# A change to a kernel

A Trainium2 kernel in raw Bass. Each change is traced through the code before it is run; then its result is given, and at the end why.

## The inputs

From the reference program:

~~~python
D_MODEL = 1024
BATCH = 1
SEQ = 1024
DEPTH = 1
DEC_BATCH = 8
DEC_SEQ = 4
PAST_LEN = 8192
PAGE_SIZE = 128
N_META = 16
CHUNK = 64
EPS = 1e-6
SSM_EXPAND = 2
D_INNER = SSM_EXPAND * D_MODEL
SSM_HEAD_DIM = 64
SSM_HEADS = D_INNER // SSM_HEAD_DIM
SSM_GROUPS = 4
SSM_STATE = 128
SSM_CONV = 4
SSM_XBC = D_INNER + 2 * SSM_GROUPS * SSM_STATE
GDN_HEADS = 8
GDN_DK = 128
GDN_DV = 128
GDN_CONV = 4
GDN_QKV = GDN_HEADS * (2 * GDN_DK + GDN_DV)
D_FF = 2816
FFN_CONV = 3
IN_SIZES = (D_INNER, SSM_XBC, SSM_HEADS, GDN_QKV, GDN_HEADS, GDN_HEADS, GDN_HEADS * GDN_DV, D_MODEL, D_MODEL)
IN_DIM = sum(IN_SIZES)
kernel_name = "hybrid_ssd_gdn_convffn_meta_step"
~~~

The reference program's inputs, by name, type and shape:

~~~text
x_prompt: float32 [1, 1024, 1024]
x_sample: float32 [8, 4, 1024]
state_ssm: float32 [1, 8, 32, 64, 128]
state_ssm_conv: float32 [1, 8, 3, 3072]
state_gdn: float32 [1, 8, 8, 128, 128]
state_gdn_conv: float32 [1, 8, 3, 3072]
state_ffn_conv: float32 [1, 8, 2, 2816]
meta_tokens: float32 [16, 1024]
norm_mix_w: float32 [1, 1024]
w_in: float32 [1, 1024, 11312]
ssm_conv_w: float32 [1, 4, 3072]
ssm_conv_b: float32 [1, 3072]
ssm_dt_bias: float32 [1, 32]
ssm_a_log: float32 [1, 32]
ssm_d: float32 [1, 32]
ssm_norm_w: float32 [1, 2048]
gdn_conv_w: float32 [1, 4, 3072]
gdn_dt_bias: float32 [1, 8]
gdn_a_log: float32 [1, 8]
gdn_norm_w: float32 [1, 128]
w_ssm_out: float32 [1, 2048, 1024]
w_gdn_out: float32 [1, 1024, 1024]
w_o: float32 [1, 1024, 1024]
norm_ffn_w: float32 [1, 1024]
w_up: float32 [1, 1024, 5632]
ffn_conv_w: float32 [1, 3, 2816]
ffn_conv_b: float32 [1, 2816]
w_down: float32 [1, 2816, 1024]
norm_f_w: float32 [1024]
~~~

## The kernel

This version passes the check below. Parts that the changes do not touch are left out, as marked.

~~~python
from contextlib import ExitStack, contextmanager
import numpy as np
import concourse.bass as bass
from concourse import mybir
ALU = mybir.AluOpType
ACT = mybir.ActivationFunctionType
AX = mybir.AxisListType.X
F32 = mybir.dt.float32
F32R = mybir.dt.float32r
BF16 = mybir.dt.bfloat16
P = 128
DM = 1024
KD = DM // P
META, SEQ, NB, NT = 16, 1024, 8, 4
TP = META + SEQ
TS = NB * NT
# ... lines 17 to 19 left out
HS, PS, G = 32, 64, 4
HPG = HS // G
HG = 8
# ... lines 23 to 31 left out
NCOL = ((0, 368), (368, 352), (720, 352))
# ... lines 33 to 41 left out
        self.sem, self.per = nc.alloc_semaphore(name), per
# ... lines 43 to 72 left out
def norm_phase(nc, tag, x, w_in, ones, hi=None, lo=None, out=None, x_in=None, con=None, masks=None, w_first=None, w_parts=None, spare=None):
    with phase(nc) as ctx:
        sb = allocator(ctx, nc)
        CN = NCOL[0][1]
# ... lines 77 to 208 left out
def project_phase(nc, d, hi, lo, scratch, sums, first, sel, tab, con, w, whi0, wlo0, O, new, late_out):
# ... lines 210 to 212 left out
    with phase(nc) as ctx:
# ... lines 214 to 241 left out
        consts_in = Loads(nc, "p_consts_in", 1, 3)
        stored = Loads(nc, "p_stored", 2, primed=16)
        def pair(name, per=1):
# ... lines 245 to 587 left out
def scan_phase(nc, d, tab, con, scratch, mixed, sums, chunk0, late_out, scan_out):
# ... lines 589 to 593 left out
    XG, ZG = HPG * PS, NHB * P
    tag = "scan"
    with phase(nc) as ctx:
# ... lines 597 to 603 left out
        vn, res, on = kbn, sqr, sqr
# ... lines 605 to 609 left out
        ss, rs, lg, be = buf("ss", [P, 3, HG]), buf("rs", [P, 2, 2, HG]), buf("lg", [P, 3, HG]), buf("os", [P, 5, HG])
# ... lines 611 to 617 left out
        S = buf("S", [P, 1, HG, P])
# ... lines 619 to 622 left out
        def both(which, pair, l, m=c):
# ... lines 624 to 640 left out
        A, B, E_ = (0, 1), (2, 3), (4, 5, 6, 7)
        PAIR = B + A
# ... lines 643 to 652 left out
        consts_in = Loads(nc, f"{tag}_consts_in", 1, 3)
        state_out = Loads(nc, f"{tag}_S_out", 1)
        h_out = Loads(nc, f"{tag}_h_out", 1)
        next_in = Loads(nc, f"{tag}_next_in", 1, 6)
# ... lines 657 to 664 left out
        m_x, m_B, m_CB, m_sseg, m_in, m_inter, m_h, m_z, m_yT = (
# ... lines 666 to 671 left out
        a_B, a_cb, a_sdec, a_ysq, a_yln, a_yrs, a_x, a_yn = (E("a_B"), E("a_cb"), E("a_sdec", 8), E("a_ysq", 4), E("a_yln"),
                                                        E("a_yrs"), E("a_x", 4), E("a_yn", 4))
        v_vb, v_ss, v_kn, v_kbn, v_AT, v_qk, v_T, v_TTn = (
# ... lines 675 to 679 left out
        v_xdt, v_wg, v_y1, v_tmp, v_y2, v_h0, v_h1, v_yz, v_ys = (
# ... lines 681 to 744 left out
        def _(pe):
# ... lines 746 to 764 left out
            def body(t, u, r, first, last):
# ... lines 766 to 780 left out
                def ssd_inter(g):
                    if g:
                        pe.wait_ge(v_yz.sem, v_yz.at(r, g))
                        pe.wait_ge(v_h1.sem, v_h1.ahead(r))
                    else:
                        pe.wait_ge(v_xdt.sem, v_xdt.at(r))
                        pe.wait_ge(a_x.sem, a_x.at(r))
                        pe.wait_ge(v_h1.sem, v_h1.ahead(r))
                    ins = pe.matmul(ps[0:c, E_[3], :], ch[:, 20 + g, :], h[:, g * HPG:(g + 1) * HPG, :].rearrange(
                        "p h v -> p (h v)"), start=True, stop=True)
                    ins.then_inc(m_inter.sem, 1)
# ... lines 792 to 882 left out
                for l in range(nl):
# ... lines 884 to 903 left out
                    if l == 4 and not last:
                        pe.wait_ge(v_h1.sem, v_h1.at(r))
                        q_sizes(r + 1)
                    for pair in range(4):
                        bk = PAIR[pair]
# ... lines 909 to 931 left out
                def with_state(bk, hb, plain):
                    for n in range(NHB):
                        hd = NHB * hb + n
                        ins = pe.matmul(ps[0:c, bk, n * P:(n + 1) * P], plain(hd),
                                        S[:, 0, hd, :], start=True, stop=True)
                    return ins
                for hb in range(2):
                    pe.wait_ge(v_TTn.sem, v_TTn.at(r, 4 * (nl - 1) + hb + 1))
                    with_state(B[hb], hb, lambda n: kT[:, n, :]).then_inc(m_KS.sem, 1)
# ... lines 941 to 945 left out
                for hb in range(2):
                    with_state(B[hb], hb, lambda n: ch[:, 24 + n, :]).then_inc(m_QS.sem, 1)
# ... lines 948 to 955 left out
                for g in range(G):
# ... lines 957 to 959 left out
                    if g == 2:
                        pe.wait_ge(v_h1.sem, v_h1.at(r))
# ... lines 962 to 976 left out
        def _(act):
# ... lines 978 to 1009 left out
            def body(t, u, r, first, last):
                ch = cd[u]
                def copy4(out, bk, ev, w):
                    act.activation(out, bank(bk, NHB, w)[0:out.shape[0]], ACT.Copy).then_inc(ev.sem, 1)
# ... lines 1014 to 1019 left out
                for hb in range(2):
                    act.wait_ge(m_seg.sem, m_seg.at(r, hb + 1))
                    act.wait_ge(v_qk.sem, v_qk.ahead(r))
                    act.activation(upper(hb), halves(bank(A[hb], NHB, c)[0:c]), ACT.Exp).then_inc(a_dec.sem, 1)
                for g in range(G):
                    act.wait_ge(v_xdt.sem, v_xdt.at(r, g + 1))
                    act.wait_ge(m_yT.sem, m_yT.ahead(r))
                    act.activation(y[0:c, g * HPG:(g + 1) * HPG, :], bank(E_[g], HPG, PS)[0:c], ACT.Copy).then_inc(a_x.sem, 1)
# ... lines 1028 to 1113 left out
        def _(dve):
            prime(dve, eps_set, sel_copied, v_wg, v_tmp, v_y1, v_h0, v_y2, v_h1, v_yz, v_xdt, v_vb, v_ss,
                  v_kn, v_kbn, v_AT, v_C, v_D1, v_D2, v_qk, v_T, v_TTn, v_res, v_o1, v_S0, v_o2,
                  v_S1, v_rq, v_oqs, v_oq, v_oss, v_ys, v_yg)
            dve.memset(eps[:, :], EPS).then_inc(eps_set.sem, 1)
            def heads(hb):
                return slice(NHB * hb, NHB * hb + NHB)
            def kq_sizes(r):
# ... lines 1122 to 1124 left out
                dve.tensor_reduce(ss[0:c, 0, :], sqr[0:c, :, :], AX, ALU.add).then_inc(v_ss.sem, 1)
# ... lines 1126 to 1131 left out
            def mean_square(r):
                dve.wait_ge(a_osq.sem, a_osq.at(r))
                dve.tensor_reduce(be[0:c, 1, :], sqr[0:c, :, :], AX, ALU.add).then_inc(v_oss.sem, 1)
# ... lines 1135 to 1148 left out
            def body(t, u, r, first, last):
# ... lines 1150 to 1163 left out
                def ssd_inter_scale(g):
                    dve.wait_ge(m_inter.sem, m_inter.at(r, g + 1))
# ... lines 1166 to 1171 left out
                def ssd_inside_add(g):
                    dve.wait_ge(m_in.sem, m_in.at(r, g + 1))
                    dve.wait_ge(p_y0.sem, p_y0.at(r, g + 1))
                    dve.tensor_tensor(group(y, g), group(y, g), bank(E_[2], HPG, PS)[0:c], ALU.add).then_inc(v_y1.sem, 1)
# ... lines 1176 to 1179 left out
                def ssd_inter_add(g):
                    dve.wait_ge(v_y1.sem, v_y1.at(r, g + 1))
                    dve.wait_ge(v_tmp.sem, v_tmp.at(r, g + 1))
                    dve.tensor_tensor(group(y, g), group(y, g), tmp[0:c, :].rearrange("p (h v) -> p h v", v=PS),
                                              ALU.add).then_inc(v_y2.sem, 1)
                def ssd_state_add(g):
# ... lines 1186 to 1188 left out
                    dve.tensor_tensor(hv, hv, ps[:, E_[2], :], ALU.add).then_inc(v_h1.sem, 1)
# ... lines 1190 to 1204 left out
                for hb in range(2):
                    dve.wait_ge(m_v.sem, m_v.at(r, hb + 1))
                    dve.tensor_tensor(vb[0:c, heads(hb), :], bank(B[hb], NHB, P)[0:c],
                                              bcast(beta[:, heads(hb)], P), ALU.mult).then_inc(v_vb.sem, 1)
# ... lines 1209 to 1213 left out
                for hb in range(2):
# ... lines 1215 to 1218 left out
                    dve.tensor_tensor(AT[0:c, heads(hb), :], bank(B[hb], NHB, c)[0:c], dec[0:c, hb, 0:4, :],
                                              ALU.mult).then_inc(v_AT.sem, 1)
                for hb in range(2):
                    both_heads = AT[0:c, 4 * hb:4 * hb + 2, :]
                    dve.wait_ge(v_AT.sem, v_AT.at(r, hb + 1))
                    dve.tensor_tensor(both_heads, both_heads, AT[0:c, 4 * hb + 2:4 * hb + 4, :], ALU.add).then_inc(v_C.sem, 1)
                for hb in range(2):
                    dve.wait_ge(m_QK.sem, m_QK.at(r, hb + 1))
                    dve.tensor_tensor(halves(qkT[0:c, heads(hb), :]), halves(bank(A[hb], NHB, c)[0:c]), upper(hb),
                                              ALU.mult).then_inc(v_qk.sem, 1)
# ... lines 1229 to 1276 left out
                for hb in range(2):
# ... lines 1278 to 1280 left out
                    for n in range(NHB):
                        hd = NHB * hb + n
                        dve.scalar_tensor_tensor(
                            out=res[0:c, hd, :], in0=bank(B[hb], NHB, P)[0:c, n, :],
                            scalar=tab["nBE"][0:c, bass.ds(t, 1), hd:hd + 1], in1=vb[0:c, hd, :],
                            op0=ALU.mult, op1=ALU.add).then_inc(v_res.sem, 1)
                dve.wait_ge(v_res.sem, v_res.at(r))
                for hb in range(2):
                    dve.wait_ge(m_QS.sem, m_QS.at(r, hb + 1))
                    dve.tensor_tensor(o[0:c, heads(hb), :], bank(B[hb], NHB, P)[0:c],
                                              bcast(at("E", t)[:, HS + NHB * hb:HS + NHB * hb + NHB], P), ALU.mult).then_inc(v_o1.sem, 1)
                dve.tensor_tensor(S[:, 0, :, :], S[:, 0, :, :], bcast(decay(t, HS, H)[:, 0, :], P), ALU.mult).then_inc(v_S0.sem, 1)
                dve.wait_ge(v_o1.sem, v_o1.at(r))
                for hb in range(2):
                    dve.wait_ge(m_AV.sem, m_AV.at(r, hb + 1))
                    dve.tensor_tensor(o[0:c, heads(hb), :], o[0:c, heads(hb), :], bank(A[hb], NHB, P)[0:c],
                                              ALU.add).then_inc(v_o2.sem, 1)
                dve.wait_ge(v_S0.sem, v_S0.at(r))
                for hb in range(2):
                    dve.wait_ge(m_SU.sem, m_SU.at(r, hb + 1))
                    dve.tensor_tensor(S[:, 0, heads(hb), :], S[:, 0, heads(hb), :], bank(B[hb], NHB, P),
                                              ALU.add).then_inc(v_S1.sem, 1)
# ... lines 1303 to 1312 left out
            dve.wait_ge(consts_in.sems[0], consts_in.at(0))
# ... lines 1314 to 1319 left out
        def _(pool):
            prime(pool, zeroed, p_y0, p_mat, p_wx, p_kw)
            for tile in (D[:, :, :, :, :], S[:, :, :, :], h[:, :, :]):
                pool.memset(tile, 0.0).then_inc(zeroed.sem, 1)
            pool.wait_ge(consts_in.sems[0], consts_in.at(0))
            def body(t, u, r, first, last):
# ... lines 1326 to 1340 left out
                for g in range(G):
# ... lines 1342 to 1345 left out
                    pool.wait_ge(a_x.sem, a_x.at(r, g + 1))
# ... lines 1347 to 1353 left out
def run_phase(nc, d, tab, con, mixed, place, states_out, scan_out):
    c, HB, XG = TS, HG // 2, HPG * PS
    RING, HALF = 5, NB // 2
# ... lines 1357 to 1359 left out
    masked = free[:, 0:NB * HG * c].rearrange("p (b h i) -> p b h i", b=NB, h=HB)
# ... lines 1361 to 1368 left out
    with phase(nc) as ctx:
# ... lines 1370 to 1372 left out
        S = buf("S", [P, NB, HG, P])
        kraw, sqr, vb, kbn = (buf(n, [P, HG, P]) for n in ("kraw", "sqr", "vb", "kbn"))
        kn = words(place)[:, NSCAN * C:NSCAN * C + HG * P].rearrange("p (h k) -> p h k", k=P)
        o, vn, res, on = kraw, kbn, sqr, sqr
        qsq, kT, kbT, AT, qkT = (buf(n, [P, HG, c]) for n in ("qsq", "kT", "kbT", "AT", "qkT"))
        dec = buf("dec", [P, 2, 6, c])
        D, X, TL = buf("D", [P, 2, 2, HB, c]), buf("X", [P, HB, c]), buf("TL", [P, HB, c])
        mat = buf("mat", [P, 2, HB, c])
        ss, rs, lg, be = buf("ss", [P, 3, HG]), buf("rs", [P, 2, HG]), buf("lg", [P, 3, HG]), buf("os", [P, 5, HG])
# ... lines 1382 to 1390 left out
        h, kwm = buf("h", [P, RING, HALF, XG]), buf("kwm", [P, 2, HG, P], F32R)
        ps = ctx.enter_context(nc.psum_tensor("run_ps", [P, 8, 512], F32))
        A, B, E_ = (0, 1), (2, 3), (4, 5, 6, 7)
        PAIR = B + A
        def sem(name):
            return nc.alloc_semaphore(f"run_{name}")
# ... lines 1397 to 1400 left out
        def heads(hb):
            return slice(HB * hb, HB * hb + HB)
# ... lines 1403 to 1406 left out
        def blocks(which, pair):
            t = D[0:c, which, 0, pair, 0:c]
            return bass.AP(tensor=t.tensor, offset=t.offset, ap=[list(t.ap[0]), [4, c // 4], [HB * c + 2, 2], [1, 2]])
        def columns(which, hb):
            t = D[0:c, which, 0, 2 * hb, 0:c]
            return bass.AP(tensor=t.tensor, offset=t.offset, ap=[list(t.ap[0]), [c, 2], [2, c // 2], [HB * c + 1, 2]])
# ... lines 1413 to 1418 left out
            return ap.rearrange("p m (b t) -> p b m t", t=NT)
        def hv(g, pair):
            unit = 2 * g + pair // 2
# ... lines 1422 to 1428 stand in the diff
        m_kT, m_kbT, m_G, m_QK, m_KQ, m_T, m_X, m_dTT, m_VN, m_AV, m_kr, m_vr = (
            sem(n) for n in ("m_kT", "m_kbT", "m_G", "m_QK", "m_KQ", "m_T", "m_X", "m_dTT", "m_VN", "m_AV", "m_kr", "m_vr"))
        m_inter, m_in, m_z, m_h, m_oT, m_SU, m_yT = (sem(n) for n in ("m_inter", "m_in", "m_z", "m_h", "m_oT", "m_SU", "m_yT"))
        a_id, a_k, a_qsq, a_ksq, a_ln, a_rs, a_dec, a_x, a_decL, a_B, a_cb = (
            sem(n) for n in ("a_id", "a_k", "a_qsq", "a_ksq", "a_ln", "a_rs", "a_dec", "a_x", "a_decL", "a_B", "a_cb"))
# ... lines 1434 to 1437 left out
        v_rep, v_tab, v_ss, v_kss, v_kn, v_xdt, v_B, v_cm, v_kq, v_kr, v_vr, v_kbn, v_vb = (
            sem(n) for n in ("v_rep", "v_tab", "v_ss", "v_kss", "v_kn", "v_xdt", "v_B", "v_cm", "v_kq", "v_kr", "v_vr", "v_kbn", "v_vb"))
        v_AT, v_C, v_qk, v_wx, v_D1, v_D2, v_wg, v_o1, v_T, v_TTn, v_res = (
            sem(n) for n in ("v_AT", "v_C", "v_qk", "v_wx", "v_D1", "v_D2", "v_wg", "v_o1", "v_T", "v_TTn", "v_res"))
        v_tmp, v_y1, v_y2, v_yz, v_o2, v_h0, v_h1, v_rq, v_oss, v_oqs, v_oms = (
            sem(n) for n in ("v_tmp", "v_y1", "v_y2", "v_yz", "v_o2", "v_h0", "v_h1", "v_rq", "v_oss", "v_oqs", "v_oms"))
# ... lines 1444 to 1447 left out
        def _(sp):
            def unit(state, j):
                return state[HALF * (j % 2):HALF * (j % 2) + HALF, :, j // 2 * XG:(j // 2 + 1) * XG].rearrange("b p n -> p b n")
            def load_h(j):
                sp.dma_start(h[:, j % RING, :, :], unit(d["ssm_old"], j)).then_inc(h_in[j % RING], 16)
# ... lines 1453 to 1462 stand in the diff
                    sp.wait_ge(m_KQ, 2)
                    sp.wait_ge(m_inter, G)
                    sp.wait_ge(p_kw, 1)
                    sp.dma_start(place[:, 2, :, :], mixed[0:KD, :, 0:NCOL[0][1]].rearrange("k p n -> p k n")).then_inc(next_in, 16)
                sp.wait_ge(v_h1, 2 * (j + 1))
                sp.dma_start(unit(d["ssm_new"][1:], j), h[:, j % RING, :, :]).then_inc(h_out[j % RING], 16)
                if j + RING < 2 * G:
                    sp.wait_ge(h_out[j], 16)
                    load_h(j + RING)
            sp.wait_ge(v_yg, 1)
            sp.wait_ge(v_ys, 2)
            sp.dma_start(mixed[:, :, TP:T].rearrange("m p n -> p m n"), REST[:, G + 3 * HG:, :]).then_inc(mixed_out, 16)
            for b in range(0, NB, 2):
                sp.wait_ge(v_S1, b + 2)
                sp.dma_start(d["gdn_new"][1 + b:3 + b].rearrange("b p n -> p b n"),
                             S[:, b:b + 2, :, :].rearrange("p b h v -> p b (h v)")).then_inc(states_out, 16)
            for n in range(RING):
                sp.wait_ge(h_out[n], 32 if n + RING < 2 * G else 16)
            sp.wait_ge(mixed_out, 16)
            sp.wait_ge(next_in, 16)
        @block.tensor
        def _(pe):
            ident = con["ident"]
            def turn(bk, tiles):
                for n in range(4):
                    ins = pe.transpose(ps[0:c, bk, n * P:(n + 1) * P], tiles[:, n, :], ident[:, :])
                return ins
            def turn_rep(bk, tile):
                for n in range(4):
                    ins = pe.transpose(ps[:, bk, n * P:(n + 1) * P], REP[:, tile + n, :, :].rearrange("p a i -> p (a i)"), ident[:, :])
                return ins
            def decays(bk, first, hidden):
                pe.matmul(ps[0:c, bk, 0:4 * c], tab["naccT"][0:3 * H + 3, TP:T], first, start=True, stop=False)
                return pe.matmul(ps[0:c, bk, 0:4 * c], con["identb"][0:c, 0:c], hidden[0:c, 0:4 * c], start=False, stop=True)
            def of(head):
                return sel[0:3 * H + 3, head:head + 4, 0:c]
            def four(bk, hb, w, lhs, rhs):
                for n in range(HB):
# ... lines 1501 to 1508 stand in the diff
                return ins
            def ssd_decays(g):
                for half in range(2):
# ... lines 1512 to 1515 left out
            def fourfold(banks, source):
                for n in range(2):
                    ins = pe.matmul(ps[:, banks[n], :], rep[0:c, :, :].rearrange("p a i -> p (a i)"),
                                    source[0:c, heads(n), :].rearrange("p h k -> p (h k)"), start=True, stop=True)
                return ins
            def ssd_inter(g):
                for half in range(2):
                    j = 2 * g + half
                    pe.wait_ge(h_in[j % RING], 16 * (j // RING + 1))
                    for b in range(HALF):
                        ins = pe.matmul(ps[0:c, E_[3], :], cm[:, HALF * half + b, g, :], h[:, j % RING, b, :],
                                        start=(half == 0 and b == 0), stop=(half == 1 and b == HALF - 1))
                ins.then_inc(m_inter, 1)
            def ssd_inside(g):
                pe.wait_ge(v_wg, g + 1)
                for n in range(HPG):
# ... lines 1532 to 1541 stand in the diff
                    for m in range(2):
                        pe.matmul(ps[:, (B, A)[pair % 2][m], :], bm[:, 2 * pair + m, :], wxs[:, g % 2, :],
                                  start=True, stop=True).then_inc(m_h, 1)
            for hb in range(2):
                turn(E_[hb], k[:, heads(hb), :]).then_inc(m_k, 1)
# ... lines 1547 to 1551 left out
            for hb in range(2):
                decays(A[hb], of(HS + HB * hb), con["late_s"]).then_inc(m_seg, 1)
# ... lines 1554 to 1557 left out
            for hb in range(2):
                turn(B[hb], v[:, heads(hb), :]).then_inc(m_v, 1)
# ... lines 1560 to 1571 left out
            pe.wait_ge(a_x, 1)
            turn_rep(E_[0], 16).then_inc(m_B, 1)
            pe.wait_ge(a_x, 2)
# ... lines 1575 to 1579 left out
            for hb in range(2):
                transpose_bank(pe, ps[:, A[hb], :], [kn[0:c, HB * hb + n, :] for n in range(HB)], c, ident).then_inc(m_kT, 1)
            pe.wait_ge(v_kbn, 1)
            for hb in range(2):
                pe.wait_ge(v_vb, hb + 1)
                transpose_bank(pe, ps[:, B[hb], :], [kbn[0:c, HB * hb + n, :] for n in range(HB)], c, ident).then_inc(m_kbT, 1)
            for hb in range(2):
                pe.wait_ge(a_kT, hb + 1)
                pe.wait_ge(a_kbT, hb + 1)
# ... lines 1589 to 1615 stand in the diff
                pe.matmul(ps[0:c, PAIR[pair], P:P + c // 2], TL[0:c, pair, :], late(X[0:c, pair, :]), start=True, stop=True)
                pe.matmul(ps[0:c, PAIR[pair], 2 * P:2 * P + c // 2], X[0:c, pair, :], late(D[0:c, 1, 1, pair, :]),
                          start=True, stop=True).then_inc(m_dTT, 1)
            pe.wait_ge(v_o1, 1)
            pe.wait_ge(v_res, HB)
# ... lines 1621 to 1636 left out
            for g in range(G):
                if g + 1 < G:
                    pe.wait_ge(v_tmp, g + 1)
                    ssd_inter(g + 1)
# ... lines 1641 to 1647 left out
                    if g + 2 < G:
                        pe.wait_ge(a_sdec, g + 2)
                        ssd_decays(g + 2)
                else:
# ... lines 1652 to 1661 stand in the diff
                    pe.wait_ge(v_h1, HALF * G - 1 + b)
                else:
                    pe.wait_ge(v_S1, b - 1)
# ... lines 1665 to 1678 left out
        def _(act):
# ... lines 1680 to 1683 left out
            for hb in range(2):
                act.wait_ge(m_k, hb + 1)
                act.activation(kraw[0:c, heads(hb), :], bank(E_[hb], HB, P)[0:c], ACT.Copy).then_inc(a_k, 1)
            act.wait_ge(a_k, 2)
            act.activation(sqr[0:c, :, :], kraw[0:c, :, :], ACT.Square).then_inc(a_ksq, 1)
            for hb in range(2):
                act.wait_ge(m_seg, hb + 1)
                act.activation(upper(hb), halves(bank(A[hb], HB, c)[0:c]), ACT.Exp).then_inc(a_dec, 1)
# ... lines 1692 to 1695 left out
            def x_rows(g):
                act.wait_ge(v_xdt, g + 1)
                act.activation(y[0:c, g * HPG:(g + 1) * HPG, :], bank(E_[g], HPG, PS)[0:c], ACT.Copy).then_inc(a_x, 1)
# ... lines 1699 to 1708 left out
            def b_masks(g):
                if g:
                    act.wait_ge(m_h, NB * g)
                for b in range(NB):
                    act.activation(bm[:, b, :], brs[:, g, :].bitcast(F32), ACT.Copy, scale=con["seq_rows"][:, b:b + 1]).then_inc(a_bm, 1)
            def state_decay(b):
                for hd in range(HG):
                    ins = act.activation(S[:, b, hd, :], S[:, b, hd, :], ACT.Copy, scale=tab["EL"][:, NC + b, HS + hd:HS + hd + 1])
# ... lines 1717 to 1731 left out
            act.activation(dec[0:c, :, 2:4, :], halves(bank(A[0], HB, c)[0:c]), ACT.Exp, scale=-1.0).then_inc(a_decL, 1)
            for hb in range(2):
                act.wait_ge(m_kT, hb + 1)
                act.activation(kT[:, heads(hb), :], bank(A[hb], HB, c), ACT.Copy).then_inc(a_kT, 1)
            for hb in range(2):
                act.wait_ge(m_kbT, hb + 1)
                act.activation(kbT[:, heads(hb), :], bank(B[hb], HB, c), ACT.Copy).then_inc(a_kbT, 1)
            act.wait_ge(m_B, 1)
            act.activation(brs[:, :, :], bank(E_[0], G, P), ACT.Copy).then_inc(a_B, 1)
            act.wait_ge(m_CB, 1)
            act.activation(cbs[0:c, :, :], bank(E_[1], G, c)[0:c], ACT.Copy).then_inc(a_cb, 1)
            x_rows(2)
# ... lines 1744 to 1757 stand in the diff
            act.wait_ge(m_kr, 1)
            act.activation(kws[:, :, :].rearrange("p h k -> p (h k)"), two_banks(B), ACT.Copy).then_inc(a_kr, 1)
            ssd_decay(1)
# ... lines 1761 to 1765 left out
            act.wait_ge(m_KQ, 2)
            for g in range(G - 1):
# ... lines 1768 to 1777 left out
                b_masks(g + 1)
# ... lines 1779 to 1800 left out
        def _(dve):
            def group(buf_, g, n=c):
                return buf_[0:n, g * HPG:(g + 1) * HPG, :]
            def weights_lo(g):
                dve.wait_ge(a_wx, g + 1)
                dve.tensor_tensor(wxs[P // 2:P, g % 2, :], wx[P // 2:P, g % 2, :], wxs[P // 2:P, g % 2, :].bitcast(F32),
                                  ALU.subtract).then_inc(v_wx, 1)
# ... lines 1808 to 1812 left out
            def output(g):
                dve.wait_ge(m_inter, g + 1)
# ... lines 1815 to 1820 left out
                dve.tensor_tensor(group(y, g), group(y, g), bank(E_[2], HPG, PS)[0:c], ALU.add).then_inc(v_y1, 1)
                dve.wait_ge(v_y1, g + 1)
                dve.wait_ge(v_tmp, g + 1)
                dve.tensor_tensor(group(y, g), group(y, g), tmp[0:c, :].rearrange("p (h v) -> p h v", v=PS), ALU.add).then_inc(v_y2, 1)
# ... lines 1825 to 1827 left out
            def to_sequences(hb):
                dve.wait_ge(a_kT, hb + 1)
                dve.tensor_copy(diagonal(masked), by_sequence(kT[:, heads(hb), :])).then_inc(v_kq, 1)
                dve.tensor_copy(diagonal(masked, c), by_sequence(q[:, heads(hb), :])).then_inc(v_kq, 1)
            def from_states(hb):
                dve.wait_ge(m_KQ, hb + 1)
                for n in range(HB):
                    hd = HB * hb + n
                    dve.scalar_tensor_tensor(out=res[0:c, hd, :], in0=bank(E_[1 + hb], HB, P)[0:c, n, :],
                                             scalar=tab["nBE"][0:c, NC:NC + 1, hd:hd + 1], in1=vb[0:c, hd, :],
                                             op0=ALU.mult, op1=ALU.add).then_inc(v_res, 1)
                dve.tensor_tensor(o[0:c, heads(hb), :], bank(E_[1 + hb], HB, P)[c:2 * c],
                                  bcast(rows("E")[:, HS + HB * hb:HS + HB * hb + HB], P), ALU.mult).then_inc(v_o1, 1)
            def first_decay(g):
                j = 2 * g
                dve.wait_ge(h_in[j % RING], 16 * (j // RING + 1))
                hg = h[:, j % RING, :, :].rearrange("p b (h v) -> p b h v", v=PS)
                dve.tensor_tensor(hg, hg, tab["EL"][:, NC:NC + HALF, g * HPG:(g + 1) * HPG].unsqueeze(3).to_broadcast(
                    [P, HALF, HPG, PS]), ALU.mult).then_inc(v_h0, 1)
            def add(g, pair):
                if pair < 2:
                    dve.wait_ge(v_h0, g + 1)
                else:
                    dve.wait_ge(p_h0, 2 * g + pair - 1)
                dve.wait_ge(m_h, NB * g + 2 * pair + 2)
                dve.tensor_tensor(hv(g, pair), hv(g, pair), two_banks((B, A)[pair % 2]), ALU.add).then_inc(v_h1, 1)
# ... lines 1854 to 1858 left out
            dve.tensor_scalar(ss[0:c, 1, :], ps[0:c, E_[2], 0:HG], EPS, None, ALU.add).then_inc(v_ss, 1)
            dve.wait_ge(a_ksq, 1)
            dve.tensor_reduce(be[0:c, 0, :], sqr[0:c, :, :], AX, ALU.add).then_inc(v_kss, 1)
            dve.wait_ge(v_kss, 1)
            dve.tensor_scalar(ss[0:c, 0, :], be[0:c, 0, :], EPS, None, ALU.add).then_inc(v_ss, 1)
# ... lines 1864 to 1872 left out
            for hb in range(2):
                dve.wait_ge(m_v, hb + 1)
                dve.tensor_tensor(vb[0:c, heads(hb), :], bank(B[hb], HB, P)[0:c], bcast(beta[:, heads(hb)], P), ALU.mult).then_inc(v_vb, 1)
# ... lines 1876 to 1881 left out
            for hb in range(2):
# ... lines 1883 to 1885 left out
                dve.tensor_tensor(AT[0:c, heads(hb), :], bank(B[hb], HB, c)[0:c], dec[0:c, hb, 0:4, :], ALU.mult).then_inc(v_AT, 1)
            for hb in range(2):
                both = AT[0:c, 4 * hb:4 * hb + 2, :]
                dve.wait_ge(v_AT, hb + 1)
                dve.tensor_tensor(both, both, AT[0:c, 4 * hb + 2:4 * hb + 4, :], ALU.add).then_inc(v_C, 1)
            for hb in range(2):
                dve.wait_ge(m_QK, hb + 1)
                dve.tensor_tensor(halves(qkT[0:c, heads(hb), :]), halves(bank(A[hb], HB, c)[0:c]), upper(hb), ALU.mult).then_inc(v_qk, 1)
            dve.wait_ge(a_B, 1)
            for n in (1, 3):
                r = slice(n * c, n * c + c)
                dve.tensor_tensor(brs[r, :, :], bank(E_[0], G, P)[r], brs[r, :, :].bitcast(F32), ALU.subtract).then_inc(v_B, 1)
            dve.wait_ge(p_zero, 2)
            dve.tensor_copy(diagonal(cm), by_sequence(REST[:, 0:G, :])).then_inc(v_cm, 1)
            dve.wait_ge(a_id, 1)
            for hb in range(2):
# ... lines 1902 to 1909 stand in the diff
                    "p (h m j) -> p h m j", h=2, j=2), ALU.subtract).then_inc(v_D1, 1)
            dve.wait_ge(a_cb, 1)
            ssd_weights(0)
            dve.wait_ge(v_kn, 1)
# ... lines 1914 to 1920 stand in the diff
            for pair in range(4):
                hb = pair // 2
                dve.wait_ge(m_dTT, pair + 1)
# ... lines 1924 to 1932 left out
            dve.tensor_tensor(kws[low, :, :].rearrange("p h k -> p (h k)"), two_banks(B)[low],
                              kws[low, :, :].bitcast(F32).rearrange("p h k -> p (h k)"), ALU.subtract).then_inc(v_kr, 1)
            dve.wait_ge(v_o1, 2)
# ... lines 1936 to 1942 stand in the diff
                dve.tensor_tensor(vns[r, :, :].rearrange("p h k -> p (h k)"), two_banks(A)[r],
                                  vns[r, :, :].bitcast(F32).rearrange("p h k -> p (h k)"), ALU.subtract).then_inc(v_vr, 1)
            for g in range(G):
# ... lines 1946 to 1949 left out
                else:
                    dve.wait_ge(m_oT, 1)
                    dve.wait_ge(consts_in, 48)
                    dve.scalar_tensor_tensor(out=gs, in0=bank(E_[0], HG, c), scalar=gnw[:, 0:1], in1=gs,
# ... lines 1954 to 1960 stand in the diff
                if g + 1 < G:
                    first_decay(g + 1)
                if g == 0:
                    dve.wait_ge(a_osq, 1)
                    dve.tensor_reduce(be[0:c, 1, :], sqr[0:c, :, :], AX, ALU.add).then_inc(v_oss, 1)
# ... lines 1966 to 1970 left out
                    dve.tensor_scalar(ss[0:c, 2, :], be[0:c, 3, :], EPS, None, ALU.add).then_inc(v_oms, 1)
# ... lines 1972 to 1978 left out
            for b in range(NB):
                dve.wait_ge(a_S0, b + 1)
                dve.wait_ge(m_SU, b + 1)
                sv = S[:, b, :, :].rearrange("p h v -> p (h v)")
                dve.tensor_tensor(sv, sv, two_banks((B, A)[b % 2]), ALU.add).then_inc(v_S1, 1)
# ... lines 1984 to 1989 left out
        def _(pool):
# ... lines 1991 to 2000 left out
            def skip(g):
                pool.wait_ge(a_x, g + 1)
                hs = slice(g * HPG, (g + 1) * HPG)
                pool.tensor_tensor(y[0:c, hs, :], y[0:c, hs, :], bcast(drow[0:c, hs], PS), ALU.mult).then_inc(p_y0, 1)
            def second_decay(g):
                j = 2 * g + 1
                pool.wait_ge(m_inter, g + 1)
                pool.wait_ge(h_in[j % RING], 16 * (j // RING + 1))
                for n in range(2):
                    hg = h[:, j % RING, 2 * n:2 * n + 2, :].rearrange("p b (h v) -> p b h v", v=PS)
                    b = NC + HALF + 2 * n
                    pool.tensor_tensor(hg, hg, tab["EL"][:, b:b + 2, g * HPG:(g + 1) * HPG].unsqueeze(3).to_broadcast(
                        [P, 2, HPG, PS]), ALU.mult).then_inc(p_h0, 1)
            pool.wait_ge(consts_in, 48)
# ... lines 2015 to 2018 left out
                skip(g)
            for l in range(2):
                for hb in range(2):
# ... lines 2022 to 2033 stand in the diff
        self.source, self.ring = source, ahead
        self.raw = sb(f"{tag}_w", [P, ahead, ku, P])
        self.hi = [sb(f"{tag}_wh{u}", [P, ku, P], F32R) for u in range(2)]
# ... lines 2037 to 2065 left out
def deep_phase(nc, tag, source, ku, nu, w_in, groups, gates, hi, lo, raw, states_out):
    CN = NCOL[0][1]
    ng, total, pairs = max(groups) + 1, 3 * KD * nu, KD // 2
    with phase(nc) as ctx:
# ... lines 2070 to 2078 left out
        def pair(name, per=1):
# ... lines 2080 to 2082 left out
        def steps(eng, start, body):
            for n in range(3):
                start(n)
                with eng.Fori(0, pairs - 1) as i:
                    for u in range(2):
                        body(n, 2 * i + u, u, pairs * n + i, (KD * n + 2 * i + u) * nu)
                for u in range(2):
                    body(n, KD - 2 + u, u, pairs * (n + 1) - 1, (KD * (n + 1) - 2 + u) * nu)
# ... lines 2091 to 2176 left out
        def _(dve):
# ... lines 2178 to 2191 left out
            def body(n, m, u, rnd, s0):
# ... lines 2193 to 2205 left out
                dve.tensor_tensor(v[:, u, 0, 0:cn], sg[:, u, 0, 0:cn], sg[:, u, 1, 0:cn], ALU.add).then_inc(summed[u].sem, 1)
# ... lines 2207 to 2214 left out
def down_phase(nc, d, source, x, ones, raw):
    CN, ku, nu = NCOL[0][1], FT // 2, 2
    total, pairs, last = 3 * KD * nu, KD // 2, len(NCOL) - 1
    with phase(nc) as ctx:
# ... lines 2219 to 2235 left out
        def steps(eng, start, body, norm):
            for n in range(3):
                start(n)
                with eng.Fori(0, pairs - 1) as i:
                    for u in range(2):
                        body(n, 2 * i + u, u, pairs * n + i, (KD * n + 2 * i + u) * nu)
                if n:
                    norm(n - 1)
                for u in range(2):
                    body(n, KD - 2 + u, u, pairs * (n + 1) - 1, (KD * (n + 1) - 2 + u) * nu)
# ... lines 2246 to 2269 left out
        def _(pool):
# ... lines 2271 to 2285 left out
            def body(n, m, u, rnd, s0):
# ... lines 2287 to 2289 left out
                pool.tensor_tensor(acc[:, n % 2, 0:cn], acc[:, n % 2, 0:cn], sq[:, u, 0:cn], ALU.add).then_inc(added[u].sem, 1)
# ... lines 2291 to 2293 left out
        def _(pe):
# ... lines 2295 to 2305 left out
            def norm(n):
                cn = NCOL[n][1]
                pe.wait_ge(added[1].sem, added[1].at(pairs * (n + 1) - 1))
# ... lines 2309 to 2355 left out
        def _(dve):
# ... lines 2357 to 2370 left out
            def body(n, m, u, rnd, s0):
# ... lines 2372 to 2380 left out
                dve.tensor_tensor(xv, xv, ps[:, u:u + 1, 0:cn], ALU.add).then_inc(read[u].sem, 1)
# ... lines 2382 to 2389 left out
def residual_phase(nc, d, hi, lo, x, ones, f_hi, f_lo, w, rstd):
    CN, pairs, last = NCOL[0][1], KD // 2, len(NCOL) - 1
    with phase(nc) as ctx:
# ... lines 2393 to 2405 left out
        def steps(eng, start, body):
            for n in range(3):
                start(n)
                for u in range(2):
                    body(n, u, u, pairs * n)
# ... lines 2411 to 2432 left out
        def _(pool):
# ... lines 2434 to 2439 left out
            def body(n, m, u, rnd):
# ... lines 2441 to 2443 left out
                pool.tensor_tensor(acc[:, n % 2, 0:cn], acc[:, n % 2, 0:cn], sq[:, u, 0:cn], ALU.add).then_inc(added[u].sem, 1)
            steps(pool, start, body)
        @block.tensor
        def _(pe):
# ... lines 2448 to 2456 left out
            def norm(n):
                cn = NCOL[n][1]
                pe.wait_ge(added[1].sem, added[1].at(pairs * (n + 1) - 1))
# ... lines 2460 to 2465 left out
        def _(act):
# ... lines 2467 to 2479 left out
            def root(n):
# ... lines 2481 to 2483 left out
                else:
                    act.wait_ge(scaled.sem, scaled.at(pairs * n - 1))
# ... lines 2486 to 2500 left out
        def _(dve):
# ... lines 2502 to 2504 left out
            def body(n, m, u, rnd):
# ... lines 2506 to 2513 left out
                dve.tensor_tensor(xv, xv, ps[:, u:u + 1, 0:cn], ALU.add).then_inc(read[u].sem, 1)
# ... lines 2515 to 2532 left out
def up_phase(nc, d, hi, lo, ffn, x, w, rstd, first):
    UW, UP = 2 + TP + 6 * NB, TP + 6 * NB
    with phase(nc) as ctx:
# ... lines 2536 to 2542 left out
        consts_in, stored, new_out = Loads(nc, "u_consts_in", 1, 3), Loads(nc, "u_stored", 1, primed=16), Loads(nc, "u_new_out", 1)
# ... lines 2544 to 2555 left out
        def _(sp):
# ... lines 2557 to 2559 left out
            sp.dma_start(cw[:, :, :], d["ffn_w"]).then_inc(consts_in.sems[0], 16)
# ... lines 2561 to 2818 left out
~~~

## The check

Each version is built for the chip and then run in the instruction-level simulator with its race detector on. The run must end, and the outputs must be finite and agree with the reference within bounds. A version can fail by a data race, a semaphore race, a deadlock, NaN or inf, wrong values, a read of memory that it has not written, or a refusal by the build. The simulator fills memory that was never written with NaN and refuses most reads of bytes that still belong to an earlier tile.

## Change 1, to the kernel above

~~~diff
--- before.py
+++ after.py
@@ -1422,7 +1422,7 @@
             return h[:, unit % RING, 2 * (pair % 2):2 * (pair % 2) + 2, :].rearrange("p b n -> p (b n)")
         def two_banks(n):
             return ps[:, n[0]:n[0] + 2, :].rearrange("p b n -> p (b n)")
-        consts_in, state_in, mixed_out, next_in = sem("consts_in"), sem("state_in"), sem("mixed_out"), sem("next_in")
+        consts_in, state_in, mixed_out, next_in = sem("consts_in"), [sem(f"state_in{n}") for n in range(2)], sem("mixed_out"), sem("next_in")
         h_in, h_out = [sem(f"h_in{n}") for n in range(RING)], [sem(f"h_out{n}") for n in range(RING)]
         m_k, m_tab, m_qss, m_seg, m_v, m_x, m_segL, m_B, m_CB, m_sseg = (
             sem(n) for n in ("m_k", "m_tab", "m_qss", "m_seg", "m_v", "m_x", "m_segL", "m_B", "m_CB", "m_sseg"))
@@ -1453,10 +1453,15 @@
             sp.dma_start(drow[:, :], d["ssm_d"].to_broadcast([P, HS])).then_inc(consts_in, 16)
             sp.dma_start(snw[:, :], d["ssm_norm"]).then_inc(consts_in, 16)
             sp.dma_start(gnw[:, :], d["gdn_norm"]).then_inc(consts_in, 16)
+            def load_states(hb):
+                sp.dma_start(S[:, :, heads(hb), :].rearrange("p b h v -> p b (h v)"),
+                             d["gdn_old"][:, :, HB * P * hb:HB * P * (hb + 1)].rearrange("b p n -> p b n")).then_inc(state_in[hb], 16)
             sp.wait_ge(scan_out, 16)
-            sp.dma_start(S[:, :, :, :].rearrange("p b h v -> p b (h v)"),
-                         d["gdn_old"].rearrange("b p n -> p b n")).then_inc(state_in, 16)
-            for j in range(RING):
+            load_states(0)
+            load_h(0)
+            load_h(1)
+            load_states(1)
+            for j in range(2, RING):
                 load_h(j)
             for j in range(2 * G):
                 if j == 2 * G - 2:
@@ -1501,8 +1506,8 @@
                     l, m = lhs(HB * hb + n), rhs(HB * hb + n)
                     ins = pe.matmul(ps[0:l.shape[1], bk, n * w:(n + 1) * w], l, m, start=True, stop=True)
                 return ins
-            def with_state(bk, hb):
-                for n in range(HB):
+            def with_state(bk, hb, ns=range(HB)):
+                for n in ns:
                     for b in range(NB):
                         ins = pe.matmul(ps[0:2 * c, bk, n * P:(n + 1) * P], masked[:, b, n, :], S[:, b, HB * hb + n, :],
                                         start=(b == 0), stop=(b == NB - 1))
@@ -1532,10 +1537,10 @@
                     ins = pe.matmul(ps[0:c, E_[2], n * PS:(n + 1) * PS], wg[0:c, n, :], xdt[0:c, g * HPG + n, :],
                                     start=True, stop=True)
                 ins.then_inc(m_in, 1)
-            def ssd_update(g):
+            def ssd_update(g, pairs=range(HALF)):
                 pe.wait_ge(v_wx, g + 1)
                 pe.wait_ge(a_bm, NB * (g + 1))
-                for pair in range(HALF):
+                for pair in pairs:
                     n = HALF * g + pair
                     if n > 1:
                         pe.wait_ge(v_h1, n - 1)
@@ -1589,27 +1594,34 @@
                 four(B[hb], hb, c, lambda n: (kT, kbT)[n % 4 // 2][:, n, :], lambda n: (kbT, kT)[n % 4 // 2][:, n, :]).then_inc(m_G, 1)
             for hb in range(2):
                 four(A[hb], hb, c, lambda n: kT[:, n, :], lambda n: q[:, n, :]).then_inc(m_QK, 1)
-            pe.wait_ge(state_in, 16)
+            pe.wait_ge(state_in[0], 16)
             pe.wait_ge(v_kq, 2)
             pe.wait_ge(a_cb, 1)
             with_state(E_[1], 0).then_inc(m_KQ, 1)
             pe.wait_ge(v_B, 2)
             ssd_decays(0)
+            pe.wait_ge(v_cm, 1)
+            pe.wait_ge(a_x, 4)
+            ssd_inter(0)
+            pe.wait_ge(v_AT, 2)
+            pe.wait_ge(v_qk, 2)
+            ssd_update(0, (0, 1))
+            pe.wait_ge(v_kq, 4)
+            pe.wait_ge(state_in[1], 16)
+            with_state(E_[2], 1, (0,))
+            ssd_update(0, (2, 3))
+            with_state(E_[2], 1, (1,))
+            pe.wait_ge(v_h1, 3)
             for hb in range(2):
                 pe.wait_ge(p_mat, hb + 1)
-                pe.wait_ge(v_AT, hb + 1)
                 transpose_bank(pe, ps[:, B[hb], :], [mat[0:c, 0, 2 * hb + n, :] for n in range(2)], c, ident).then_inc(m_T, 1)
-            pe.wait_ge(v_kq, 4)
-            pe.wait_ge(a_x, 3)
-            with_state(E_[2], 1).then_inc(m_KQ, 1)
+            with_state(E_[2], 1, (2, 3)).then_inc(m_KQ, 1)
+            pe.wait_ge(v_h1, HALF)
             for pair in range(4):
                 pe.wait_ge(p_mat, 3 + pair // 2)
                 pe.wait_ge(v_qk, 2)
                 pe.wait_ge(v_D1, 2)
                 pe.matmul(ps[0:c, PAIR[pair], 0:c], mat[0:c, 1, pair, :], blocks(0, pair), start=True, stop=True).then_inc(m_X, 1)
-            pe.wait_ge(v_cm, 1)
-            pe.wait_ge(a_x, 4)
-            ssd_inter(0)
             for pair in range(4):
                 pe.wait_ge(a_X, pair + 1)
                 pe.wait_ge(a_R, pair + 1)
@@ -1652,10 +1664,11 @@
                     pe.wait_ge(a_sdec, G)
                     pe.wait_ge(v_on, 1)
                     transpose_bank(pe, ps[:, E_[0], :], [on[0:c, n, :] for n in range(HG)], c, ident).then_inc(m_oT, 1)
-                if g == 0:
+                if g == 1:
                     pe.wait_ge(v_kr, 1)
                     pe.wait_ge(v_vr, 2)
-                ssd_update(g)
+                if g:
+                    ssd_update(g)
             for b in range(NB):
                 pe.wait_ge(a_kwm, b + 1)
                 if b < 2:
@@ -1744,14 +1757,14 @@
             x_rows(3)
             weights_hi(0)
             weights_hi(1)
+            act.wait_ge(v_B, 2)
+            b_masks(0)
             ssd_decay(0)
             for pair in range(4):
                 act.wait_ge(v_D2, pair // 2 + 1)
                 act.activation(TL[0:c, pair, :].rearrange("p (m h j) -> p m h j", h=2, j=2), blocks(1, pair), ACT.Copy).then_inc(a_R, 1)
                 act.wait_ge(m_X, pair + 1)
                 act.activation(X[0:c, pair, :], ps[0:c, PAIR[pair], 0:c], ACT.Copy).then_inc(a_X, 1)
-            act.wait_ge(v_B, 2)
-            b_masks(0)
             for hb in range(2):
                 act.wait_ge(m_VN, hb + 1)
                 act.activation(vn[0:c, heads(hb), :], bank(A[hb], HB, P)[0:c], ACT.Copy).then_inc(a_vn, 1)
@@ -1902,8 +1915,13 @@
                 dve.wait_ge(p_mat, hb + 1)
                 dve.tensor_tensor(columns(1, hb), columns(1, hb), mat[0:c, 0, 2 * hb:2 * hb + 2, :].rearrange(
                     "p h (m j) -> p h m j", j=2), ALU.subtract).then_inc(v_D2, 1)
+            weights_lo(0)
             dve.wait_ge(m_KQ, 1)
             to_sequences(1)
+            dve.wait_ge(m_inter, 1)
+            first_decay(0)
+            for pair in range(HALF):
+                add(0, pair)
             for hb in range(2):
                 dve.wait_ge(m_T, hb + 1)
                 dve.tensor_tensor(columns(0, hb), columns(0, hb), ps[0:c, B[hb], 0:2 * c].rearrange(
@@ -1914,7 +1932,6 @@
             dve.wait_ge(v_kss, 1)
             dve.wait_ge(v_vb, 2)
             from_states(0)
-            weights_lo(0)
             weights_lo(1)
             dve.tensor_tensor(be[0:c, 2, :], rs[0:c, 1, :], rs[0:c, 1, :], ALU.mult).then_inc(v_rq, 1)
             from_states(1)
@@ -1936,7 +1953,6 @@
             for hb in range(2):
                 dve.wait_ge(m_AV, hb + 1)
                 dve.tensor_tensor(o[0:c, heads(hb), :], o[0:c, heads(hb), :], bank(A[hb], HB, P)[0:c], ALU.add).then_inc(v_o2, 1)
-            first_decay(0)
             dve.wait_ge(a_vr, 1)
             for n in (1, 3):
                 r = slice(n * c, n * c + c)
@@ -1954,7 +1970,7 @@
                                              op0=ALU.mult, op1=ALU.mult).then_inc(v_yg, 1)
                     dve.wait_ge(a_ysq, G)
                     dve.tensor_scalar(yss[0:c, 1, :], yss[0:c, 0, :], 1.0 / XG, EPS, ALU.mult, ALU.add).then_inc(v_yms, 1)
-                for pair in range(HALF):
+                for pair in range(HALF if g else 0):
                     add(g, pair)
                 if g + 2 < G:
                     weights_lo(g + 2)
@@ -2022,12 +2038,13 @@
                     pool.wait_ge(v_C, hb + 1)
                     hs = slice(2 * hb, 2 * hb + 2)
                     pool.tensor_tensor(mat[0:c, l, hs, :], AT[0:c, 4 * hb:4 * hb + 2, :], bmid(lev[0:c, l, :], 2), ALU.mult).then_inc(p_mat, 1)
+            second_decay(0)
             pool.wait_ge(v_kn, 1)
             pool.wait_ge(m_x, G)
             pool.tensor_tensor(kw[0:c, :, :], kn[0:c, :, :], bcast(rows("W")[:, HS:H], P), ALU.mult).then_inc(p_kw, 1)
             weights(2)
             weights(3)
-            for g in range(G):
+            for g in range(1, G):
                 second_decay(g)
 class Splitter:
     def __init__(self, nc, sb, tag, source, ku, ahead=2):
~~~

### Trace

1. Hunks in order.
- `state_in` becomes two semaphores.
- SP loads `S` as head halves, in the order states 0, h 0, h 1, states 1, h 2..4.
- `with_state` takes `ns`, and `ssd_update` takes `pairs`.
- PE: `ssd_inter(0)` (bank 7) and `ssd_update(0)` (banks 2,3 then 0,1, twice) move before `m_T`. The second `with_state` on bank 6 is split into heads 0 / 1 / 2,3. The `v_AT` wait moves, and waits on `v_h1` 3 and 4 are added.
- The late PE loop skips `ssd_update(0)`, with the `v_kr`/`v_vr` waits now at g == 1.
- ACT: `b_masks(0)` moves before `ssd_decay(0)`.
- DVE: `weights_lo(0)`, `first_decay(0)` and the four `add(0, pair)` move before `m_T`'s reader, and the late adds for g 0 go.
- Pool: `second_decay(0)` follows the `mat` loop.

2. State loads. With HB = 4 and P = 128, half hb covers 512 columns, `d["gdn_old"][:, :, 512*hb:512*(hb+1)]`. The target `S[:, :, heads(hb), :]` merges h and v into 512 contiguous words, so both sides are [128, 8, 512]. `heads` is defined before the block. Each semaphore has one DMA of 16, so a wait at 16 means that all of it landed; the Trainium skill's DMA page says that only the full count means this. Both loads follow `sp.wait_ge(scan_out, 16)`.

3. Which reader uses which half? `with_state(E_[1], 0)` reads heads 0..3 after `state_in[0]`. The calls on `E_[2]` read `HB*1+n`, heads 4..7, after `pe.wait_ge(state_in[1], 16)`. ACT's later scaling of `S` comes after `act.wait_ge(m_KQ, 2)`, and PE raises `m_KQ` to 2 only after both waits. Both halves are ordered.

4. Split product on bank 6. Group n = 0 runs b 0..7 with start at b 0 and stop at b 7 and finishes before `ssd_update` goes on; the same holds for n = 1, 2 and 3. A start clears accumulation bits over the bank, not its data, and no other group is open there, so finished columns stay. `x_rows(2)` must have left bank 6: `pe.wait_ge(a_x, 4)` is stronger than the removed 3. `masked` for half 1 is covered by `v_kq` 4. The increment comes once, after heads 2 and 3, so `m_KQ` still ends at 2.

5. `ssd_inter(0)` early. Bank 7 is freed by `a_x` 4, `cm` is ready at `v_cm` 1, and `h` units 0 and 1 at `h_in[0]` and `h_in[1]`. It increments `m_inter` to 1. Does a decay overwrite `h` under this read? DVE gains `dve.wait_ge(m_inter, 1)` before `first_decay(0)`, and `second_decay` has `pool.wait_ge(m_inter, g + 1)`. Neither can start early.

6. Banks 0..3 under `ssd_update(0, (0, 1))`. Pair 0 writes banks 2,3, which held m_G; the reader is AT, and `v_AT` 2 is waited. Pair 1 writes banks 0,1, which held m_QK; the reader is qkT, and `v_qk` 2 is waited. The operands are `wxs` slot 0 after `v_wx` 1 and `bm` after `a_bm` 8. `m_h` reaches 4.

7. Pairs 2 and 3. n = 2 waits `v_h1` 1, so add 0 has left banks 2,3. n = 3 waits `v_h1` 2, so add 1 has left banks 0,1. `m_h` reaches 8. Then `pe.wait_ge(v_h1, 3)` frees banks 2,3 for the `m_T` transposes, and `pe.wait_ge(v_h1, HALF)`, i.e. 4, frees banks 0,1 for m_X. m_X pairs 0 and 1 go to banks 2,3, whose m_T data DVE has read by `v_D1` 2. The PSUM page makes two engines on one bank an error, and every reuse here has such a wait.

8. DVE side. `add(0,0)` needs `v_h0` 1 and `m_h` 2; `add(0,1)` needs `m_h` 4; `add(0,2)` needs `p_h0` 1 and `m_h` 6; `add(0,3)` needs `p_h0` 2 and `m_h` 8. `first_decay` covers unit 0 (pairs 0,1), and Pool's two products cover unit 1 (pairs 2,3). Each add touches its own half unit, so the consecutive adds are independent.

9. Is there a cycle? PE's first update needs `v_wx` 1. DVE reaches `weights_lo(0)` after D2, which needs `p_mat` 2, from Pool after `v_C`, itself produced earlier on DVE. It also needs `a_wx` 1, from ACT after `x_rows(3)`. `a_bm` 8 comes after `weights_hi(1)` and `v_B` 2, with `v_B` earlier on DVE. ACT meets `ssd_decay(0)` only after the masks, and its PE producer `ssd_decays(0)` has already issued.

10. Continuing the chain: PE's `v_kq` 4 comes from `to_sequences(1)`, which needs `m_KQ` 1, already issued. DVE then waits `m_inter` 1, issued before the updates. Adds 2 and 3 need PE's second call, which needs adds 0 and 1 and the state load, not m_T. Pool reaches `second_decay(0)` after `mat`, before `kw`. `ssd_weights(0)` on DVE stays after D1. No back edge appears. The bodies of `weights`, `weights_hi` and `ssd_weights` are left out; the shown order places `weights(2)` and `weights(3)` after this stretch.

11. SP ring. `v_h1` 2 now comes earlier, so unit 0 is stored and `load_h(5)` refills slot 0 sooner. The old reader `ssd_inter(0)` finished before `first_decay(0)`, hence before `v_h1` 2. Unit 1 goes out at `v_h1` 4, after Pool's `p_h0` 2. Unit 5's readers ask `h_in[0]` for 32. The refill cannot pass a reader.

12. Late loop. At g = 0 there is no update. At g = 1 the waits `v_kr` 1 and `v_vr` 2 still precede the first writes of banks 0..3 after the fourfold copies. n = 4 waits `v_h1` 3, n = 5 waits 4, and n = 7 waits 6. Adds for g = 1 start at `v_h1` 5 as before; the total stays 16, so SU's `HALF * G - 1 + b` = 15, 16 is met.

13. Mask reuse: `b_masks(1)` waits `m_h` 8, now met early, and that is exactly the last reader of g 0's masks. Where `bm` and `wxs` lie is left out, so whether `bm` shares bytes with something read during the X loop cannot be read here. The printed lines show no such sharing.

14. Weighing: no fault was found in counts, banks or order. The arithmetic per element is unchanged, so values should agree. The riskiest new access is `ssd_update(0)` filling banks 0..3 before the transposes and m_X. It is closed by `v_AT`/`v_qk` 2 before it and `v_h1` 3 and `HALF` after it. The forecast is a pass, with the remaining doubt on the unseen buffer layout and helper bodies.

Verdict before the run: it passes the check (chance of passing: 86 in 100).

### Result

The version passed the check.

## Why change 1 passed

A near version failed with a semaphore race:

~~~text
SemaphoreRace: PE (I-14992) waits for semaphore $104 run_state_in >= 16, which can be met by SP (I-14831) (incremented it to 16) and also by SP (I-14834) (incremented it to 32): on hardware the wait may pass after either.
~~~

From that version to this one:

~~~diff
--- before.py
+++ after.py
@@ -1423,5 +1423,5 @@
         def two_banks(n):
             return ps[:, n[0]:n[0] + 2, :].rearrange("p b n -> p (b n)")
-        consts_in, state_in, mixed_out, next_in = sem("consts_in"), sem("state_in"), sem("mixed_out"), sem("next_in")
+        consts_in, state_in, mixed_out, next_in = sem("consts_in"), [sem(f"state_in{n}") for n in range(2)], sem("mixed_out"), sem("next_in")
         h_in, h_out = [sem(f"h_in{n}") for n in range(RING)], [sem(f"h_out{n}") for n in range(RING)]
         m_k, m_tab, m_qss, m_seg, m_v, m_x, m_segL, m_B, m_CB, m_sseg = (
@@ -1456,5 +1456,5 @@
             def load_states(hb):
                 sp.dma_start(S[:, :, heads(hb), :].rearrange("p b h v -> p b (h v)"),
-                             d["gdn_old"][:, :, HB * P * hb:HB * P * (hb + 1)].rearrange("b p n -> p b n")).then_inc(state_in, 16)
+                             d["gdn_old"][:, :, HB * P * hb:HB * P * (hb + 1)].rearrange("b p n -> p b n")).then_inc(state_in[hb], 16)
             sp.wait_ge(scan_out, 16)
             load_states(0)
@@ -1595,5 +1595,5 @@
             for hb in range(2):
                 four(A[hb], hb, c, lambda n: kT[:, n, :], lambda n: q[:, n, :]).then_inc(m_QK, 1)
-            pe.wait_ge(state_in, 16)
+            pe.wait_ge(state_in[0], 16)
             pe.wait_ge(v_kq, 2)
             pe.wait_ge(a_cb, 1)
@@ -1608,5 +1608,5 @@
             ssd_update(0, (0, 1))
             pe.wait_ge(v_kq, 4)
-            pe.wait_ge(state_in, 32)
+            pe.wait_ge(state_in[1], 16)
             with_state(E_[2], 1, (0,))
             ssd_update(0, (2, 3))
~~~

The place most easily broken is the split load of `S`. SP issues `load_states(0)`, `load_h(0)`, `load_h(1)`, `load_states(1)` with no wait among them, so both state DMAs can be in flight together. PE needs heads 0..3 for `with_state(E_[1], 0)` before it needs heads 4..7 for the calls on `E_[2]`, the first of which is `with_state(E_[2], 1, (0,))`.

The line that keeps this right is `.then_inc(state_in[hb], 16)`, with `pe.wait_ge(state_in[0], 16)` and `pe.wait_ge(state_in[1], 16)`. Each semaphore then receives one increment of 16, so each wait can be met by one DMA only.

The near version counted both loads on one `state_in`. Its message names PE (I-14992) waiting for `run_state_in >= 16`, which SP (I-14831) meets at 16 and SP (I-14834) at 32; these are likely the two `load_states` calls. The later `pe.wait_ge(state_in, 32)` is not in the message.

The deciding rule is the one the message applies: a wait that either of two increments can meet is refused, unless the increment that it did not count is ordered after the wait or after the increment that it counted. The Trainium skill's DMA page gives the chip's reason: a DMA's 16 arrives in per-engine parts, so the second load's parts can fill the count while some of the first has not landed. That outcome for this kernel is not run, and the simulator's pass does not settle the chip.

The trace in hindsight. Step 2 decided it: "Each semaphore has one DMA of 16, so a wait at 16 means that all of it landed"; step 3 then matched each half of `S` to its reader. The recount agrees: `m_h` 4 then 8, `v_h1` 1 and 2 for n = 2 and 3, 16 adds in all, and 15 and 16 for the first two SU waits.

Step 13 left the place of `bm` open, step 10 the helper bodies, and step 3's scaling of `S` rests on left-out calls of `state_decay`. The pass settles these for the simulator's run only. The trace never asked what one shared state semaphore would do, though step 2 holds the fact that answers it.

To carry over. When one DMA load is split in two so that a reader can start on the first part, check that each part in flight has its own semaphore, or that the second is not issued until a wait has seen the first's full count.
